# A change to a kernel

A Trainium2 kernel in raw Bass. Each change is traced through the code before it is run; then its result is given, and at the end why.

## The inputs

From the reference program:

~~~python
D_MODEL = 1024
BATCH = 1
SEQ = 1024
DEPTH = 1
PLE_DIM = 256
W_CONV = D_MODEL
CONV_GROUPS = 8
CONV_K = 31
HG_HEAD_DIM = 128
W_HGRN = D_MODEL
HG_HEADS = W_HGRN // HG_HEAD_DIM
W_MIX = W_CONV + W_HGRN
CHUNK = 64
EPS = 1e-6
W_IN_COLS = 3 * W_CONV + 4 * W_HGRN
_first_inputs = first_inputs
_narrow_inputs = first_inputs
Q_BLOCK = 128
MAX_STREAM_OFFSET = 4096
D_RNN = D_MODEL
LRU_BLOCK_W = 256
LRU_BLOCKS = D_RNN // LRU_BLOCK_W
CONV_W = 4
LRU_C = 8.0
MLA_HEADS = 16
V_HEAD = D_MODEL // MLA_HEADS
QK_NOPE = 64
QK_ROPE = 32
QK_HEAD = QK_NOPE + QK_ROPE
Q_LORA = 768
KV_LORA = 256
ROPE_THETA = 10000.0
N_BRANCH = 2
IN_SPLITS = (D_RNN, D_RNN, Q_LORA, KV_LORA, QK_ROPE, N_BRANCH * D_MODEL)
D_IN = sum(IN_SPLITS)
N_GROUPS = 4
EXPERTS_PER_GROUP = 8
N_EXPERTS = N_GROUPS * EXPERTS_PER_GROUP
TOP_K = 2
D_EXPERT = 256
MOE_BLOCK = 128
_drawn_inputs = setup_inputs
def setup_inputs(seed=0):
    out = dict(first_inputs(seed))
    for name, value in second_inputs(seed + 1).items():
        if name != "x":
            out[name + "_2"] = value
    return out
def setup_inputs(seed=0):
    import zlib
    import numpy as np
    out = dict(_drawn_inputs(seed))
    spreads = {}
    factors = {'norm_mix_g_2': 8.0,
     'w_in_2': 2.791,
     'conv_w_2': 22.648,
     'conv_b_2': 64.0,
     'lru_wa_2': 64.0,
     'lru_ba_2': 64.0,
     'lru_wx_2': 64.0,
     'lru_bx_2': 64.0,
     'lru_lambda_2': 64.0,
     'q_a_g_2': 8.0,
     'w_uq_2': 8.0,
     'kv_a_g_2': 8.0,
     'w_ukv_2': 8.0,
     'q_norm_g_2': 8.0,
     'k_norm_g_2': 8.0,
     'w_out_2': 2.752,
     'norm_ffn_g_2': 8.0,
     'router_group_w_2': 6.4,
     'router_group_b_2': 64.0,
     'router_expert_w_2': 6.262,
     'router_expert_b_2': 55.729,
     'w_gate_2': 5.892,
     'w_up_2': 5.533,
     'w_down_2': 5.532}
    for name, (base, spread) in spreads.items():
        noise = np.random.default_rng([zlib.crc32(name.encode()), seed]).standard_normal(out[name].shape)
        drawn = base * np.exp(spread * noise) if base else spread * noise
        out[name] = __import__('jax').numpy.asarray(drawn.astype(out[name].dtype))
    for name, factor in factors.items():
        out[name] = (out[name] * factor).astype(out[name].dtype)
    return out
~~~

## The kernel

This version passes the check below. Parts that the changes do not touch are left out, as marked.

~~~python
from contextlib import ExitStack
import numpy as np
import concourse.bass as bass
from concourse import mybir
from concourse.bass import ds
ALU = mybir.AluOpType
ACT = mybir.ActivationFunctionType
AX = mybir.AxisListType
F32 = mybir.dt.float32
F32R = mybir.dt.float32r
I32 = mybir.dt.int32
U8 = mybir.dt.uint8
P = 128
T = 1024
D = 1024
NT = T // P
ND = D // P
HALF = 512
CONV_K = 31
LEVELS = 7
EPS = 1e-6
# ... lines 22 to 30 left out
    before = np.triu(np.ones((P, P), np.float32), 1)
# ... lines 32 to 49 left out
def build(nc, a, out):
    ctx = ExitStack()
    with ctx:
        ctx.enter_context(nc.allow_non_contiguous_dma(reason="parameter vectors and small tables"))
        def sb(name, shape, dt=F32):
            return ctx.enter_context(nc.sbuf_tensor(name, shape, dt))
        in_use = []
        def sem(name):
            in_use.append(nc.alloc_semaphore(name))
            return in_use[-1]
# ... lines 60 to 64 left out
        PS = ctx.enter_context(nc.psum_tensor("PS", [P, 8, HALF], F32))
# ... lines 66 to 75 left out
        ident, mean, before = square[:, 0, :], square[:, 1, :], square[:, 2, :]
# ... lines 77 to 90 left out
        def split_hi(act, dst, src):
            return act.activation(dst, src, ACT.Copy)
        def split_lo(eng, dst, src, hi):
            return eng.tensor_tensor(dst, src, hi.bitcast(F32), ALU.subtract)
        def banks(b, n=2):
            return PS[:, b:b + n, :].rearrange("p b n -> p (b n)")
        def col(name, j, k=0):
            r = ROWS[name] + k
            return cols[:, ds(j, 1), r:r + 1].rearrange("p a b -> p (a b)")
        s_const = sem("s_const")
        s_rows = sem("s_rows")
# ... lines 102 to 108 stand in the diff
        s_turned_rows = sem("s_turned_rows")
        s_lb = sem("s_lb")
        s_lbexp = sem("s_lbexp")
        s_lbound = sem("s_lbound")
        s_ulo = sem("s_ulo")
        rows = part(0, (D,))
        scratch = part(1 * T, (2, D))
# ... lines 116 to 118 left out
        LN_G = part(3 * T, (D,))
        s_uhi = sem("s_uhi")
        WRAW = [part((20 + k) * T, (ND, P)) for k in range(2)]
        FIRST_COL = [0, D, 4 * D, 3 * D, 5 * D, 6 * D]
# ... lines 123 to 126 left out
        sumsq, meansq, root, rstd = (small[:, 8 * k:8 * k + 8] for k in range(4))
        lbound, lslack, t0, t1 = (small[:, 32 + 8 * k:40 + 8 * k] for k in range(4))
        SLOT = [part(k * T, (T,)) for k in range(25)]
        SQUARES = region("SQUARES", [P, T])
# ... lines 131 to 154 left out
        eps = small[:, 64:65]
        NBLK = 48
        NE, NGRP, EPG = 32, 4, 8
        xd_dram = nc.dram_tensor("xd_dram", [NE * P + 2 * T, D], F32).ap()
        y_dram = nc.dram_tensor("y_dram", [NBLK * P, D], F32).ap()
# ... lines 160 to 213 left out
        def hold(eng):
            eng.sem_inc(s_held, 1)
# ... lines 216 to 226 left out
        with nc.Block() as block:
            @block.sync
            def _(sp):
# ... lines 230 to 255 left out
                sp.dma_start(LN_G, a["ln_g"].to_broadcast([P, D])).then_inc(s_gain, 16)
# ... lines 257 to 307 left out
            def _(pe):
# ... lines 309 to 356 left out
                def scores(i, q):
                    keys, queries = KEYS[i % 2], (QDEC if q else QUERIES[i % 2])
                    if q == 0:
                        pe.wait_ge(s_olow, i)
                        pe.wait_ge(s_keys, i + 1)
                        pe.wait_ge(s_q, i + 1)
                    elif q == 1:
                        pe.wait_ge(s_oroot, i)
                        pe.wait_ge(s_qd, i + 1)
                    else:
                        pe.wait_ge(s_upd, LEVELS * i + q - 1)
                    if q in (2, 3, 4):
                        pe.wait_ge(s_amask, (LEVELS + 1) * i + (1, 3, 4)[q - 2])
                    elif q == 5:
                        pe.wait_ge(s_croot, i + 1)
                    elif q >= 6:
                        pe.wait_ge(s_amask, (LEVELS + 1) * i + q - 1)
                    for c in range(NT):
                        last = pe.matmul(SCORE_PAIR[q][:, c * P:(c + 1) * P], keys[:, c * P:(c + 1) * P],
                                         queries[:, c * P:(c + 1) * P], start=True, stop=True)
                    last.then_inc(s_aprod, 1)
# ... lines 378 to 489 left out
            @block.scalar
            def _(act):
# ... lines 492 to 498 left out
                def glu(j, h):
# ... lines 500 to 503 left out
                    act.activation(GLU[:, h * HALF:(h + 1) * HALF], PS[:, 2 + h, :], ACT.Sigmoid).then_inc(s_glu, 1)
                def evacuate(n):
# ... lines 506 to 510 left out
                    elif s == 2:
                        act.activation(FORGET[p], pair, ACT.Sigmoid)
                        act.activation(KEYS[p], pair, ACT.Sigmoid, scale=-1.0).then_inc(s_forget, 1)
                        act.drain()
                        act.activation(FORGET[p], FORGET[p], ACT.Identity, scale=lslack[:, j:j + 1],
                                       bias=lbound[:, j:j + 1]).then_inc(s_f, 1)
                        act.activation(KEYS[p], KEYS[p], ACT.Identity, scale=lslack[:, j:j + 1]).then_inc(s_keys, 1)
                    elif s == 3:
                        act.activation(QUERIES[p], pair, ACT.Silu).then_inc(s_q, 1)
                    elif s == 4:
                        act.activation(VT, pair, ACT.Copy).then_inc(s_vt, 1)
                    elif s == 5:
                        act.activation(GATE_S[p], pair, ACT.Silu).then_inc(s_gate, 1)
                def values(j):
                    act.wait_ge(s_vturn, j + 1)
                    act.activation(VALUES[j % 2], banks(0), ACT.Copy).then_inc(s_vev, 1)
                def inverse_root(v, src, done):
                    act.activation(v, src, ACT.Ln, bias=eps)
                    act.drain()
                    act.activation(v, v, ACT.Exp, scale=-0.5).then_inc(done, 1)
                def head_root(i):
                    act.wait_ge(s_oms, i + 1)
                    inverse_root(HSQ, HIGH, s_oroot)
# ... lines 534 to 539 left out
                def conv_out(c):
# ... lines 541 to 543 left out
                    act.activation(COUT[c % 2], ACC[c % 2], ACT.Silu,
                                   scale=col("cnorm_g", c), bias=col("cnorm_b", c)).then_inc(s_cout, 1)
# ... lines 546 to 548 left out
                def key_decays(i):
                    act.wait_ge(s_kdt, i + 1)
                    act.activation(KDEC, LOW, ACT.Copy).then_inc(s_kdec, 1)
                def head_square(i):
                    act.wait_ge(s_o, i + 1)
                    act.activation(HSQ, LOW, ACT.Square).then_inc(s_osq, 1)
                def root_of(m):
# ... lines 556 to 564 stand in the diff
                             banks(4 + 2 * (m % 2)).rearrange("p (c t) -> p c t", c=ND)).then_inc(s_uhi, 1)
                act.wait_ge(s_epsv, 1)
                root_of(0)
# ... lines 568 to 586 left out
                act.activation(t0, t0, ACT.Exp)
                act.activation(t1, t1, ACT.Exp)
                act.drain()
                act.nop().then_inc(s_lbexp, 1)
                for n in range(8):
# ... lines 592 to 596 left out
                    elif n % NPROJ >= 2:
# ... lines 598 to 602 left out
                for i in range(NHEAD):
                    n = NPROJ * i + 8
                    if i:
                        head_root(i - 1)
# ... lines 607 to 635 left out
                head_root(NHEAD - 1)
                for n in range(PW0 + 3, NFLAT):
                    upper(n)
            @block.gpsimd
            def _(pool):
                pool.memset(eps, EPS).then_inc(s_epsv, 1)
                for i in range(NHEAD):
                    pool.wait_ge(s_f, i + 1)
                    if i:
                        pool.wait_ge(s_state, i)
                    for m in range(1, LEVELS + 1):
                        if m > 1:
                            pool.wait_ge(s_gp, LEVELS * i + m - 1)
                        g = pairs(decays(i % 2, m - 1))
                        pool.tensor_tensor(decays(i % 2, m), g[:, :, 0], g[:, :, 1], ALU.mult).then_inc(s_gp, 1)
            @block.vector
            def _(dve):
# ... lines 653 to 657 left out
                def pad(c):
                    dve.drain()
                    for h in range(2):
                        dve.wait_ge(s_glu, 2 * c + h + 1)
                        at = CONV_K - 1 + h * HALF
                        dve.tensor_tensor(PAD[:, at:at + HALF], PS[:, h, :], GLU[:, h * HALF:(h + 1) * HALF],
# ... lines 664 to 725 left out
                                             ALU.mult).then_inc(s_ohead, 1)
                def product(t):
                    dve.wait_ge(s_proj, PW0 + t + 1)
# ... lines 729 to 735 stand in the diff
                    dve.wait_ge(s_uhi, m + 1)
                    split_lo(dve, ULO[:, :, m * P:(m + 1) * P],
                             banks(4 + 2 * (m % 2)).rearrange("p (c t) -> p c t", c=ND),
# ... lines 739 to 742 left out
                scale(0)
                scale(1)
                tokens_lo(0)
                scale(2)
                tokens_lo(1)
                scale(3)
# ... lines 749 to 751 left out
                scale(4)
                lower(1)
                scale(5)
                tokens_lo(4)
                scale(6)
                tokens_lo(5)
                scale(7)
# ... lines 759 to 761 left out
                dve.tensor_copy(cols.rearrange("p j r -> p (j r)"), PS[:, 3, 0:ND * NROWS]).then_inc(s_params, 1)
# ... lines 763 to 769 left out
                dve.nop().then_inc(s_lb, 1)
# ... lines 771 to 778 left out
                dve.reciprocal(lslack, lslack)
# ... lines 780 to 877 left out
        def stream_hi(act, n, raw, hi, land, used, done):
            act.wait_ge(land[n % NRAW], 16 * (n // NRAW) + 16)
            if n >= 2:
                act.wait_ge(used, n - 1)
# ... lines 882 to 885 left out
        with nc.Block() as block:
            @block.sync
            def _(sp):
                for n in range(4 * ND):
                    stream_load(sp, n, a["w_out"], n % (2 * ND), n // (2 * ND), W3RAW, s_w3land, s_w3lo)
                    if n == NRAW:
                        sp.wait_ge(s_pturn, 1)
                        sp.dma_start(WPP, a["w_pp"].rearrange("o (k p) n -> p (o k) n", p=P)).then_inc(s_wpp, 16)
                        sp.dma_start(FINAL_G, a["final_g"].rearrange("(o d) -> o d", o=1).to_broadcast([P, D])
                                     ).then_inc(s_wpp, 16)
            @block.tensor
            def _(pe):
                pe.wait_ge(s_ptok, 32)
                for k in range(2):
                    for m in range(NT):
                        last = pe.transpose(banks(4 + 2 * k)[:, m * P:(m + 1) * P],
                                            PTOK[m // 4][:, m % 4, k * P:(k + 1) * P], ident)
                last.then_inc(s_pturn, 1)
                pe.wait_ge(s_pfeat, 2)
                for n in range(4 * ND):
                    h, k = n // (2 * ND), n % (2 * ND)
                    pe.wait_ge(s_w3lo, n + 1)
                    if h == 0:
                        pe.wait_ge(s_blo, k + 1)
                    lhs = BHI[k // ND], BLO[k // ND]
                    for m in range(NT):
                        if h and k == 0:
                            pe.wait_ge(s_h, m + 1)
                        for i, (x, y) in enumerate(passes(lhs, (W3HI[n % 2], W3LO[n % 2]))):
                            last = pe.matmul(PS[:, m, :], x[:, k % ND, m * P:(m + 1) * P], y[:],
                                             start=(k == i == 0), stop=(k == 2 * ND - 1 and i == 2))
                        if k == 2 * ND - 1:
                            last.then_inc(s_hprod, 1)
                    if k < 2 * ND - 1:
                        last.then_inc(s_w3used, 1)
                    else:
                        pe.drain()
                        pe.nop().then_inc(s_w3used, 1)
            @block.vector
            def _(dve):
                dve.wait_ge(s_pturn, 1)
                dve.tensor_copy(PFEAT[:, 0, :], banks(4)).then_inc(s_pfeat, 1)
                dve.wait_ge(s_x3, 16)
                def sums(h):
                    for m in range(NT):
                        dve.wait_ge(s_hprod, NT * h + m + 1)
                        r = HTOK[:, m, h * HALF:(h + 1) * HALF]
                        dve.tensor_tensor(r, PS[:, m, :], r, ALU.add).then_inc(s_h, 1)
                for n in range(4 * ND):
                    if n < 2 * ND:
                        dve.wait_ge(s_bhi, n + 1)
                        c, k = n // ND, n % ND
                        split_lo(dve, BLO[c][:, k, :], BRANCH[c][:, k, :], BHI[c][:, k, :]).then_inc(s_blo, 1)
                    stream_lo(dve, n, W3RAW, W3HI, W3LO, s_w3hi, s_w3lo)
                    if n == 2 * ND:
                        sums(0)
                sums(1)
                dve.wait_ge(s_hss, 1)
                dve.tensor_scalar(meansq, sumsq, 1.0 / D, EPS, ALU.mult, ALU.add).then_inc(s_hvar, 1)
                dve.wait_ge(s_hroot, 1)
                dve.reciprocal(rstd, root)
            @block.scalar
            def _(act):
                act.wait_ge(s_pturn, 1)
                act.activation(PFEAT[:, 1, :], banks(6), ACT.Copy).then_inc(s_pfeat, 1)
                def upper(n):
                    if n == ND:
                        act.wait_ge(s_yland, 16)
                    split_hi(act, BHI[n // ND][:, n % ND, :], BRANCH[n // ND][:, n % ND, :]).then_inc(s_bhi, 1)
                upper(0)
                for n in range(4 * ND):
                    stream_hi(act, n, W3RAW, W3HI, s_w3land, s_w3used, s_w3hi)
                    if n + 1 < 2 * ND:
                        upper(n + 1)
                for m in range(NT):
                    act.wait_ge(s_h, NT + m + 1)
                    act.activation(SQUARES[:], HTOK[:, m, :], ACT.Square,
                                   accum_out=sumsq[:, m:m + 1])
                    act.drain()
                act.nop().then_inc(s_hss, 1)
                act.wait_ge(s_hvar, 1)
                act.activation(root, meansq, ACT.Sqrt).then_inc(s_hroot, 1)
# ... lines 968 to 997 left out
        def root_mean_square(act, ready, before_them, n, src):
# ... lines 999 to 1002 left out
            act.nop().then_inc(s_st[0], 1)
            act.wait_ge(s_st[1], n)
            act.activation(root, meansq, ACT.Sqrt).then_inc(s_st[2], 1)
        def reciprocal_roots(dve, n):
            dve.wait_ge(s_st[0], n)
            dve.tensor_scalar(meansq, sumsq, 1.0 / D, EPS, ALU.mult, ALU.add).then_inc(s_st[1], 1)
# ... lines 1009 to 1018 left out
        with nc.Block() as block:
            @block.sync
            def _(sp):
                for n in range(2 * ND):
                    stream_load(sp, n, a["w_pg"], n % ND, n // ND, W4RAW, s_w4land, s_w4lo)
                for m in range(NT):
                    sp.wait_ge(s_x1, m + 1)
                    sp.dma_start(x1_dram[m], HTOK[:, m, :]).then_inc(s_x1st, 16)
                sp.wait_ge(s_x1st, 16 * NT)
            @block.tensor
            def _(pe):
# ... lines 1030 to 1047 left out
                for n in range(2 * ND):
# ... lines 1049 to 1060 left out
                    else:
                        pe.drain()
                        pe.nop().then_inc(s_w4used, 1)
# ... lines 1064 to 1070 left out
            def _(act):
# ... lines 1072 to 1076 left out
                for m in range(NT):
                    act.wait_ge(s_peprod, m + 1)
                    act.activation(PETOK[:, m, :], banks(4 + 2 * (m % 2)), ACT.Copy).then_inc(s_petok, 1)
# ... lines 1080 to 1086 left out
                def gates(h):
                    for m in range(NT):
# ... lines 1089 to 1092 left out
                        act.activation(GATES[m % 2], PS[:, m, :], ACT.Sigmoid).then_inc(s_gsig, 1)
# ... lines 1094 to 1102 left out
                act.nop().then_inc(s_st[0], 1)
                act.wait_ge(s_st[1], 1)
                act.activation(root, meansq, ACT.Sqrt).then_inc(s_st[2], 1)
# ... lines 1106 to 1110 left out
            def _(dve):
# ... lines 1112 to 1175 left out
        one = small[:, 65:66]
# ... lines 1177 to 1194 left out
        with nc.Block() as block:
            @block.sync
            def _(sp):
# ... lines 1198 to 1231 left out
            def _(pe):
# ... lines 1233 to 1268 left out
            def _(act):
# ... lines 1270 to 1276 left out
                def evacuate_one(b, n):
                    act.wait_ge(s_rproj, NX * b + n + 1)
                    t, pair, later = n % 2, banks(2 * (n % 2)), not (isinstance(b, int) and b == 0)
                    if n < 2:
                        if later:
                            act.wait_ge(s_xa, 2 * b)
                        act.activation(RPAD[t][:, 3:], pair, ACT.Copy).then_inc(s_revac, 1)
# ... lines 1284 to 1292 left out
                def gates(b, t):
# ... lines 1294 to 1297 left out
                    act.activation(INP[t], banks(6), ACT.Sigmoid, bias=col("lru_bx", 2 * b + t)).then_inc(s_riev, 1)
                def block_of(b, more=True):
# ... lines 1300 to 1315 left out
                    for t in range(2):
                        act.activation(THMUL[t], THMUL[t], ACT.Sqrt, scale=2.0).then_inc(s_mroot, 1)
# ... lines 1318 to 1320 left out
                act.activation(CREC[1], CREC[1], ACT.Exp, scale=-1.0).then_inc(s_softexp, 1)
                act.wait_ge(s_soft, 2)
                act.activation(CREC[3], CREC[2], ACT.Ln).then_inc(s_softexp, 1)
# ... lines 1324 to 1330 left out
            def _(dve):
# ... lines 1332 to 1364 left out
                def body(b, more):
# ... lines 1366 to 1411 left out
                body(NB - 1, False)
# ... lines 1413 to 1421 left out
        NG, GH, NTASK = 4, 4, 4 * NT
        NPAIR = NTASK // 2
        SCALE = 96 ** -0.5
        QFEAT, KFEAT = part(0, (GH, T)), part(4 * T, (GH, T))
# ... lines 1426 to 1428 left out
        PROB = [part(11 * T + 512, (T,)), SQUARES[:]]
        VTOK = part(12 * T + 512, (NT, GH, 64))
        PROBT = [part(14 * T + 512 + 2 * k * T, (NT, 2 * P)) for k in range(2)]
        WQHI = rounded("WQHI", "arena", 14 * T + 512, [P, 6, 384])
        WKVHI = rounded("WKVHI", "arena", 16 * T + 768, [P, 2, HALF])
        QK = [part(18 * T + 512 + 768 * k, (2 * GH, 96)) for k in range(3)]
        QKSQ = part(20 * T + 768, (2 * GH, 96))
# ... lines 1436 to 1442 left out
        ROT = [part(24 * T + 512 + 256 * k, (2, 2 * GH, 16)) for k in range(2)]
# ... lines 1444 to 1447 left out
        headss = small[:, 144:208]
        rowmax = small[:, 208:210]
        rowsum = small[:, 232:264]
# ... lines 1451 to 1476 left out
        s_qms = sem("s_qms")
        s_qroot = sem("s_qroot")
        s_rot = sem("s_rot")
        s_qkturn = sem("s_qkturn")
        s_feat = sem("s_feat")
        s_score = sem("s_score")
        s_max = sem("s_max")
        s_prob = sem("s_prob")
        s_pturn7 = sem("s_pturn7")
        s_probt = sem("s_probt")
        s_probtb = sem("s_probtb")
        s_pv = sem("s_pv")
        s_y = sem("s_y")
        s_recb = sem("s_recb")
# ... lines 1491 to 1496 stand in the diff
            act.wait_ge(s_wup, 32 * g + 32)
            if k < 6:
# ... lines 1499 to 1501 left out
            act.activation(dst, src, ACT.Identity, scale=gain).then_inc(s_uphi, 1)
# ... lines 1503 to 1509 left out
        with nc.Block() as block:
            @block.sync
            def _(sp):
                def load(n):
                    if n >= NRAW:
                        sp.wait_ge(s_w6lo, n - NRAW + 1)
                    c0 = 2 * D + n // ND * NTHIRD
# ... lines 1517 to 1538 left out
                for g in range(1, NG):
# ... lines 1540 to 1543 left out
                sp.wait_ge(s_qkv, NT * NG)
                sp.dma_start(RB[:], a["w_out_2"].rearrange("o (k p) n -> p (o k) n", p=P)).then_inc(s_w8, 16)
            @block.tensor
            def _(pe):
                for n in range(3 * ND):
                    c, k = n // ND, n % ND
                    pe.wait_ge(s_w6lo, n + 1)
                    for m in range(NT):
                        if c and k == 0:
                            pe.wait_ge(s_levac, NT * (c - 1) + m + 1)
                        for i, (x, y) in enumerate(passes((U2HI, U2LO), (W6HI[n % 2], W6LO[n % 2]))):
                            last = pe.matmul(PS[:, m, 0:NTHIRD], x[:, k, m * P:(m + 1) * P], y[:],
# ... lines 1556 to 1560 left out
                    else:
                        pe.drain()
                        pe.nop().then_inc(s_w6used, 1)
# ... lines 1564 to 1572 left out
                def project(g, m):
# ... lines 1574 to 1578 left out
                    for k in range(ND):
# ... lines 1580 to 1582 left out
                        o = PS[:, m % 2, 0:384] if k < 6 else PS[:, 2 + m % 2, :]
                        for i, (x, y) in enumerate(passes((LATHI, LATLO), w)):
                            last = pe.matmul(o, x[:, k, m * P:(m + 1) * P], y, start=(k in (0, 6) and i == 0),
                                             stop=(k in (5, 7) and i == 2))
                    last.then_inc(s_qkv, 1)
# ... lines 1588 to 1594 stand in the diff
                    else:
# ... lines 1596 to 1602 stand in the diff
                    h, i = n // NT, n % NT
                    if n < 2:
                        pe.wait_ge(s_qev, NT * g + NT)
                    else:
                        pe.wait_ge(s_prob, NTASK * g + n - 1)
                    if h == 0:
                        pe.wait_ge(s_feat, NT * g + i + 1)
                    o = banks(2 * (n % 2))
                    for c0 in range(0, (i + 1) * P, HALF):
                        c1 = min(c0 + HALF, (i + 1) * P)
                        last = pe.matmul(o[:, c0:c1], QFEAT[0:96, h, i * P:(i + 1) * P], KFEAT[0:96, h, c0:c1],
                                         start=True, stop=True)
                    last.then_inc(s_score, 1)
                def probabilities_done(g, n):
                    pe.wait_ge(s_probt, NTASK * g + n + 1)
                    if late_tasks(n):
                        pe.wait_ge(s_probtb, 4 * GH * g + late_tasks(n))
                def turn(g, n):
                    i = n % NT
                    pe.wait_ge(s_prob, NTASK * g + n + 1)
# ... lines 1623 to 1629 stand in the diff
                def values(g, q):
                    h, p = divmod(q, NT // 2)
                    probabilities_done(g, 2 * q + 1)
                    if q >= 2:
                        pe.wait_ge(s_y, NPAIR * g + q - 1)
                    else:
                        pe.wait_ge(s_feat, NT * g + NT)
                    o, t = PS[:, 6 + q % 2, 0:2 * P], h // 2
                    for c in range(2 * p + 1):
                        pe.matmul(o, VTOK[:, c, 2 * t:2 * t + 2, :].rearrange("p h d -> p (h d)"),
                                  PROBT[q % 2][:, c, :], start=(c == 0), stop=False)
                    c = 2 * p + 1
                    pe.matmul(o[:, P:2 * P], VTOK[:, c, 2 * t:2 * t + 2, :].rearrange("p h d -> p (h d)"),
                              PROBT[q % 2][:, c, P:2 * P], start=False, stop=True).then_inc(s_pv, 1)
                def spread_reciprocals(g):
                    pe.wait_ge(s_recb, g + 1)
                    for t in range(2):
                        if t:
                            pe.wait_ge(s_y, NPAIR * (g + 1))
                        for i in range(NT):
                            last = pe.transpose(banks(4 + 2 * t)[:, i * P:(i + 1) * P],
                                                PROB[t][:, i * P:(i + 1) * P], ident)
                        last.then_inc(s_recmap, 1)
                for m in range(3):
                    turn_latents(m)
                for g in range(NG):
                    for m in range(NT):
                        project(g, m)
                        if g == 0 and m < 2:
                            for k in ((3, 4), (5, 6, 7))[m]:
                                turn_latents(k)
# ... lines 1661 to 1673 stand in the diff
                    spread_reciprocals(g)
            @block.scalar
            def _(act):
                def square(src, total):
                    act.activation(SQUARES[:, 0:src.shape[-1]], src, ACT.Square, accum_out=total)
                    act.drain()
                for n in range(3 * ND):
# ... lines 1681 to 1695 left out
                act.nop().then_inc(s_lss, 1)
# ... lines 1697 to 1700 left out
                def evacuate(g, m):
                    n = NT * g + m
                    qk, kv = QK[n % 3], PS[:, 2 + m % 2, :].rearrange("p (h d) -> p h d", h=GH)
# ... lines 1704 to 1706 left out
                    act.activation(qk[:, 0:GH, :].rearrange("p h d -> p (h d)"), PS[:, m % 2, 0:384], ACT.Identity,
                                   scale=latms[:, 0, m:m + 1])
                    act.activation(qk[:, GH:, 0:64], kv[:, :, 0:64], ACT.Identity, scale=latms[:, 1, m:m + 1])
                    act.activation(VTOK[:, m], kv[:, :, 64:], ACT.Identity, scale=latms[:, 1, m:m + 1]
                                   ).then_inc(s_qev, 1)
                    act.activation(qk[:, GH:, 64:96], KPE[:, m:m + 1, :].to_broadcast([P, GH, NROPE]), ACT.Copy)
                    act.drain()
                    if n:
                        act.wait_ge(s_qms, n)
                    act.activation(QKSQ, qk, ACT.Square).then_inc(s_qsq, 1)
                def features(g, m):
# ... lines 1718 to 1724 stand in the diff
                    n = NT * g + m
# ... lines 1726 to 1731 stand in the diff
                latents_hi(1)
                latents_hi(2)
                act.wait_ge(s_lrec, 1)
                for g in range(NG):
                    for m in range(NT):
                        evacuate(g, m)
                        if m >= 2:
                            features(g, m - 2)
                        head_root(g, m)
# ... lines 1741 to 1768 stand in the diff
                            up_hi(act, g + 1, k)
            @block.vector
            def _(dve):
                def latents(c):
                    for m in range(NT):
                        dve.wait_ge(s_lproj, NT * c + m + 1)
                        dve.tensor_copy(LAT[:, m, c * NTHIRD:(c + 1) * NTHIRD], PS[:, m, 0:NTHIRD]
                                        ).then_inc(s_levac, 1)
                def rotary_tables():
# ... lines 1778 to 1800 left out
                    dve.nop().then_inc(s_ang, 1)
# ... lines 1802 to 1821 left out
                dve.tensor_scalar(latms[:, 0], latss[:, 0], 1.0 / NQ, EPS, ALU.mult, ALU.add)
                dve.tensor_scalar(latms[:, 1], latss[:, 1], 1.0 / NKV, EPS, ALU.mult, ALU.add)
                dve.drain()
                dve.nop().then_inc(s_lms, 1)
                latents_lo(0)
                dve.wait_ge(s_lroot, 1)
                dve.reciprocal(latms, latms).then_inc(s_lrec, 1)
# ... lines 1829 to 1841 stand in the diff
                    dve.tensor_tensor(qk[:, GH:, :], qk[:, GH:, :], v[:, GH:].rearrange("p (h o) -> p h o", o=1)
                                      .to_broadcast([P, GH, 96]), ALU.mult)
                    dve.tensor_scalar(v[:, 0:GH], v[:, 0:GH], SCALE, None, ALU.mult)
                    dve.drain()
                    for u in range(2):
                        r = qk[:, u * GH:(u + 1) * GH, 64:96]
                        dve.tensor_tensor(r, r, GAINS[:, u:u + 1, 64:96].to_broadcast([P, GH, NROPE]), ALU.mult)
                    dve.drain()
                    x1, x2 = qk[:, :, 64:80], qk[:, :, 80:96]
                    for k, x in enumerate((x1, x2)):
                        for j, table in enumerate((COS, SIN)):
                            dve.tensor_tensor(ROT[k][:, j], x, table[:, m:m + 1, :].to_broadcast([P, 2 * GH, 16]),
# ... lines 1854 to 1858 left out
                    dve.nop().then_inc(s_rot, 1)
                def largest(g, n):
                    i = n % NT
                    w = (i + 1) * P
                    s, r = banks(2 * (n % 2)), rowmax[:, n % 2:n % 2 + 1]
                    if n >= 2:
                        dve.wait_ge(s_prob, NTASK * g + n - 1)
                    dve.wait_ge(s_score, NTASK * g + n + 1)
                    dve.memset(s[0:64, w - 64:w], -1e30)
                    dve.drain()
                    dve.tensor_reduce(r, s[:, 0:w], AX.X, ALU.max)
                    dve.drain()
                    dve.scalar_tensor_tensor(r, r, -1.0, headss[:, 8 * i + n // NT:8 * i + n // NT + 1], ALU.mult,
                                             ALU.mult).then_inc(s_max, 1)
                def turned(g, n):
                    c = min(n % NT + 1, 4)
                    dve.wait_ge(s_pturn7, NTASK * g + n + 1)
                    if n >= 4:
                        dve.wait_ge(s_pv, NPAIR * g + n // 2 - 1)
                    dve.tensor_copy(PROBT[n // 2 % 2][:, 0:c, n % 2 * P:(n % 2 + 1) * P],
                                    PS[:, 4, 0:c * P].rearrange("p (c t) -> p c t", t=P)).then_inc(s_probt, 1)
                def shares(g, q):
# ... lines 1881 to 1883 left out
                    dve.wait_ge(s_pv, NPAIR * g + q + 1)
                    at = slice(h % 2 * 64, h % 2 * 64 + 64)
# ... lines 1886 to 1900 stand in the diff
                    dve.reciprocal(rowsum, rowsum)
                    dve.drain()
                    for t in range(2):
                        rec = rowsum.rearrange("p (h m) -> p m h", h=GH)[:, :, 2 * t:2 * t + 2]
                        last = dve.tensor_copy(PROB[t].rearrange("p (m h d) -> p m h d", h=2, d=64),
# ... lines 1906 to 1908 left out
                    if g + 1 < NG:
                        for k in range(5):
                            up_lo(dve, g + 1, k)
                    shares(g, NPAIR - 1)
                    if g + 1 < NG:
                        for k in range(5, ND):
                            up_lo(dve, g + 1, k)
                    for t in range(2):
                        dve.wait_ge(s_recmap, 2 * g + t + 1)
# ... lines 1918 to 1925 left out
        NOVER = NBLK - NE
        h2_dram = nc.dram_tensor("h2_dram", [NT, P, D], F32).ap()
        list_dram = nc.dram_tensor("list_dram", [NOVER * P + 2 * T, 1], I32).ap()
        W8HI, MHI = rounded("W8HI", "arena", 0, [P, ND, D]), rounded("MHI", "arena", 8 * T, [P, ND, T])
        W8LO, MLO = rounded("W8LO", "RB", 0, [P, ND, D]), rounded("MLO", "RA", 0, [P, ND, T])
# ... lines 1931 to 1941 left out
        BLOCKAT = part(22 * T + 648, (NOVER,))
# ... lines 1943 to 1950 left out
        OFBLOCK = part(19 * T, (NOVER, NE))
        BLKF = part(19 * T + 512, (NOVER,))
# ... lines 1953 to 1961 left out
        BLKI = sb("BLKI", [P, NOVER], I32)
        USEDI = sb("USEDI", [P, 1], I32)
        SLOTI = sb("SLOTI", [P, NE], I32)
        LISTI = sb("LISTI", [P, NOVER], I32)
# ... lines 1966 to 2053 left out
        s_yg = [sem(f"s_yg{k}") for k in range(2 * NT)]
        s_sum = sem("s_sum")
        s_out = sem("s_out")
# ... lines 2057 to 2065 stand in the diff
                def load_weights(b):
                    r = b % NRW
                    if b < 2:
                        sp.wait_ge(s_h2p, NT)
                    elif b < NRW:
# ... lines 2071 to 2087 left out
                sp.dma_start(FFN_G, a["norm_ffn_g_2"].to_broadcast([P, D])).then_inc(s_wr, 16)
# ... lines 2089 to 2109 left out
                def body(i):
                    e = sp.value_load(BLKI[0:1, ds(i, 1)], min_val=0, max_val=NE - 1)
                    sp.wait_ge(s_odone, i)
                    hold(sp)
                    weights(1, e, s_oland, s_oland)
                overflow(sp, body)
# ... lines 2116 to 2119 left out
            @block.tensor
            def _(pe):
                def product(m, h, k):
                    for i, (x, y) in enumerate(passes((MHI, MLO), (W8HI, W8LO))):
                        last = pe.matmul(PS[:, 2 * (m % 2) + h, :], x[:, k, m * P:(m + 1) * P],
# ... lines 2125 to 2133 left out
                def logits(m):
# ... lines 2135 to 2137 left out
                    for k in range(ND):
                        last = pe.matmul(PS[:, 6, 0:NGRP + NE], XNT[m % 2][:, k, :], WROUTE[:, k, :],
# ... lines 2140 to 2240 left out
                def body(i):
                    pe.wait_ge(s_oxland, 16 * i)
                    transposed(banks(0), XB[0], s_oturn)
                    pe.wait_ge(s_oxt, i)
                    pe.wait_ge(s_oland, 48 * i)
                    for u in range(2):
                        for k in range(ND):
                            last = pe.matmul(PS[:, 2, u * 256:(u + 1) * 256], XTF[:, k, :], GURAW[1][:, u, k, :],
                                             start=(k == 0), stop=(k == ND - 1))
                    last.then_inc(s_ogu, 1)
                    pe.wait_ge(s_ohb, i)
                    hidden(HB[0][:, 0:256], 0, s_ohbt)
                    pe.wait_ge(s_oht, i)
                    out_of(HT[0], DOWN[1], s_odown)
                overflow(pe, body)
            @block.scalar
            def _(act):
# ... lines 2258 to 2260 left out
                def root_of(m):
# ... lines 2262 to 2264 left out
                    act.nop().then_inc(s_ss, 1)
                    act.wait_ge(s_ms, m + 1)
                    act.activation(root[:, m:m + 1], meansq[:, m:m + 1], ACT.Sqrt).then_inc(s_rt, 1)
                def features(m):
                    act.wait_ge(s_xnturn, m + 1)
                    if m >= 2:
                        act.wait_ge(s_log, m - 1)
                    act.activation(XNT[m % 2].rearrange("p c t -> p (c t)"), banks(4), ACT.Copy).then_inc(s_xnt, 1)
# ... lines 2273 to 2285 left out
                def silu(b):
# ... lines 2287 to 2289 left out
                    act.activation(HB[b % 2][:, 256:512], PS[:, 2 + b % 2, 0:256], ACT.Silu).then_inc(s_gact, 1)
                def store(b):
# ... lines 2292 to 2294 left out
                    act.activation(YB[b % 2], banks(6), ACT.Copy).then_inc(s_yb, 1)
# ... lines 2296 to 2307 left out
                for n, v in enumerate((GGRP, W1)):
                    act.wait_ge(s_gsub, n + 1)
                    act.activation(v, v, ACT.Exp).then_inc(s_gexp, 1)
# ... lines 2311 to 2320 left out
                def body(i):
                    act.wait_ge(s_oturn, i)
                    act.activation(XTF.rearrange("p k t -> p (k t)"), banks(0), ACT.Copy).then_inc(s_oxt, 1)
                    act.wait_ge(s_ogu, i)
                    act.activation(HB[0][:, 256:512], PS[:, 2, 0:256], ACT.Silu).then_inc(s_oact, 1)
                    act.wait_ge(s_odown, i)
                    act.activation(YB[0], banks(6), ACT.Copy).then_inc(s_oyb, 1)
                    act.wait_ge(s_oyb, i)
                    hold(act)
                    act.dma_start(y_dram[ds(i * P + NE * P, P), :], YB[0]).then_inc(s_oyst, 16)
                    act.wait_ge(s_oyst, 16 * i)
                    hold(act)
                    act.sem_inc(s_odone, 1)
# ... lines 2334 to 2336 left out
            def _(pool):
# ... lines 2338 to 2340 left out
                pool.dma_start(list_dram[0:NOVER * P].rearrange("(b p) o -> p (b o)", p=P), LISTI[:]).then_inc(s_zlist, 16)
# ... lines 2342 to 2377 left out
                pool.dma_start(LISTI[:], list_dram[0:NOVER * P].rearrange("(b p) o -> p (b o)", p=P)).then_inc(s_listed, 16)
# ... lines 2379 to 2395 left out
                def body(i):
                    pool.wait_ge(s_odone, i)
                    hold(pool)
                    gather(XB[0], LISTI[:, ds(i, 1)], s_oxland)
# ... lines 2400 to 2408 left out
            def _(dve):
# ... lines 2410 to 2416 left out
                def sums(m):
                    dve.wait_ge(s_h2p, m + 1)
                    for h in range(2):
                        r = RC[:, m, h * HALF:(h + 1) * HALF]
                        dve.tensor_tensor(r, PS[:, 2 * (m % 2) + h, :], r, ALU.add).then_inc(s_h2, 1)
# ... lines 2422 to 2435 left out
                def choose(n):
# ... lines 2437 to 2464 left out
                    dve.nop().then_inc(s_pick, 1)
                def rows(n):
# ... lines 2467 to 2479 left out
                    dve.nop().then_inc(s_rows8, 1)
                def slots_used():
# ... lines 2482 to 2485 left out
                    dve.nop().then_inc(s_slots, 1)
# ... lines 2487 to 2498 left out
                def queues():
# ... lines 2500 to 2515 left out
                    dve.nop().then_inc(s_listrows, 1)
# ... lines 2517 to 2528 left out
                    dve.nop().then_inc(s_blk, 1)
# ... lines 2530 to 2546 left out
                def hidden(b):
# ... lines 2548 to 2551 left out
                    dve.tensor_copy(HT[b % 2].rearrange("p k t -> p (k t)"), PS[:, 4, at:at + 256]).then_inc(s_hte, 1)
# ... lines 2553 to 2587 left out
                def body(i):
                    dve.wait_ge(s_oact, i)
                    hold(dve)
                    dve.tensor_tensor(HB[0][:, 0:256], HB[0][:, 256:512], PS[:, 2, 256:512], ALU.mult
                                      ).then_inc(s_ohb, 1)
                    dve.wait_ge(s_ohbt, i)
                    hold(dve)
                    dve.tensor_copy(HT[0].rearrange("p k t -> p (k t)"), PS[:, 4, 0:256]).then_inc(s_oht, 1)
# ... lines 2596 to 2620 left out
~~~

## The check

Each version is built for the chip and then run in the instruction-level simulator with its race detector on. The run must end, and the outputs must be finite and agree with the reference within bounds. A version can fail by a data race, a semaphore race, a deadlock, NaN or inf, wrong values, a read of memory that it has not written, or a refusal by the build. The simulator fills memory that was never written with NaN and refuses most reads of bytes that still belong to an earlier tile.

## Change 1, to the kernel above

~~~diff
--- before.py
+++ after.py
@@ -102,7 +102,7 @@
         s_x = [sem(f"s_xtile{m}") for m in range(NT)]
         s_zero = sem("s_zero")
         s_gain = sem("s_gain")
-        s_rstd = sem("s_rstd")
+        s_root = sem("s_root")
         s_scaled = sem("s_scaled")
         s_turned = sem("s_turned")
         s_params = sem("s_params")
@@ -556,9 +556,8 @@
                     act.wait_ge(s_x[m], 16)
                     act.activation(scratch[:, m % 2, :], xtile[:, m, :], ACT.Square, accum_out=sumsq[:, m:m + 1])
                     act.drain()
-                    act.activation(root[:, m:m + 1], sumsq[:, m:m + 1], ACT.Ln, scale=1.0 / D, bias=eps)
-                    act.drain()
-                    act.activation(rstd[:, m:m + 1], root[:, m:m + 1], ACT.Exp, scale=-0.5).then_inc(s_rstd, 1)
+                    act.activation(root[:, m:m + 1], sumsq[:, m:m + 1], ACT.Sqrt, scale=1.0 / D, bias=eps
+                                   ).then_inc(s_root, 1)
                 def tokens_hi(m):
                     act.wait_ge(s_turned, m + 1)
                     split_hi(act, UHI[:, :, m * P:(m + 1) * P],
@@ -729,7 +728,9 @@
                     dve.scalar_tensor_tensor(GATES3[t], banks(2 * (t % 2)), col("b_pw2", t), GATES3[t],
                                              ALU.add, ALU.mult).then_inc(s_cgated, 1)
                 def scale(m):
-                    dve.wait_ge(s_rstd, m + 1)
+                    dve.wait_ge(s_root, m + 1)
+                    dve.reciprocal(rstd[:, m:m + 1], root[:, m:m + 1])
+                    dve.drain()
                     dve.scalar_tensor_tensor(xtile[:, m, :], xtile[:, m, :], rstd[:, m:m + 1], LN_G, ALU.mult,
                                              ALU.mult).then_inc(s_scaled, 1)
                 def tokens_lo(m):
@@ -1491,6 +1492,8 @@
         s_recmap = sem("s_recmap")
         s_shared = sem("s_shared")
         s_merged = sem("s_merged")
+        def head_banks(m):
+            return 4 + 2 * (m % 2) if m < 6 else 6
         def late_tasks(n):
             return n // NT * 4 + max(0, n % NT - 3)
         def up_hi(act, g, k):
@@ -1588,7 +1591,9 @@
                 def turn_heads(g, m):
                     n = NT * g + m
                     pe.wait_ge(s_rot, n + 1)
-                    if m >= 2:
+                    if m >= 6:
+                        pe.wait_ge(s_feat, n)
+                    elif m >= 2:
                         pe.wait_ge(s_feat, n - 1)
                     elif g:
                         pe.wait_ge(s_shared, 2 * g)
@@ -1596,7 +1601,7 @@
                         pe.wait_ge(s_latlo, NT)
                     for u in range(2):
                         for h in range(GH):
-                            last = pe.transpose(PS[0:96, 4 + 2 * (m % 2) + u, h * P:(h + 1) * P],
+                            last = pe.transpose(PS[0:96, head_banks(m) + u, h * P:(h + 1) * P],
                                                 QK[n % 3][:, u * GH + h, :], ident)
                     last.then_inc(s_qkturn, 1)
                 def scores(g, n):
@@ -1623,7 +1628,7 @@
                     if n:
                         probabilities_done(g, n - 1)
                     else:
-                        pe.wait_ge(s_feat, NT * g + NT - 1)
+                        pe.wait_ge(s_feat, NT * g + NT - 3)
                     for c in range(i + 1):
                         last = pe.transpose(banks(4)[:, c * P:(c + 1) * P], PROB[n % 2][:, c * P:(c + 1) * P], ident)
                     last.then_inc(s_pturn7, 1)
@@ -1661,13 +1666,14 @@
                         if m >= 2:
                             turn_heads(g, m - 2)
                     scores(g, 0)
+                    scores(g, 1)
                     turn_heads(g, 6)
-                    scores(g, 1)
-                    turn_heads(g, 7)
                     for n in range(NTASK):
-                        if 2 <= n + 1 < NTASK:
-                            scores(g, n + 1)
+                        if n + 2 < NTASK:
+                            scores(g, n + 2)
                         turn(g, n)
+                        if n == 0:
+                            turn_heads(g, 7)
                         if n and n % 2 == 0:
                             values(g, n // 2 - 1)
                     values(g, NPAIR - 1)
@@ -1718,7 +1724,7 @@
                     act.wait_ge(s_qkturn, NT * g + m + 1)
                     for u, dst in enumerate((QFEAT, KFEAT)):
                         last = act.activation(dst[0:96, :, m * P:(m + 1) * P],
-                                              PS[0:96, 4 + 2 * (m % 2) + u, :].rearrange("p (h t) -> p h t", h=GH),
+                                              PS[0:96, head_banks(m) + u, :].rearrange("p (h t) -> p h t", h=GH),
                                               ACT.Identity, scale=nope[0:96, u:u + 1])
                     last.then_inc(s_feat, 1)
                 def head_root(g, m):
@@ -1726,6 +1732,29 @@
                     act.wait_ge(s_qms, n + 1)
                     v = headss[:, 8 * m:8 * m + 8]
                     act.activation(v, v, ACT.Sqrt).then_inc(s_qroot, 1)
+                def exponential(g, n):
+                    i = n % NT
+                    w = (i + 1) * P
+                    act.wait_ge(s_max, NTASK * g + n + 1)
+                    if n >= 2:
+                        act.wait_ge(s_pturn7, NTASK * g + n - 1)
+                    elif g:
+                        act.wait_ge(s_recmap, 2 * g)
+                    act.activation(PROB[n % 2][:, 0:w], banks(2 * (n % 2))[:, 0:w], ACT.Exp,
+                                   scale=headss[:, 8 * i + n // NT:8 * i + n // NT + 1],
+                                   bias=rowmax[:, n % 2:n % 2 + 1], accum_out=rowsum[:, n:n + 1])
+                    act.drain()
+                    act.nop().then_inc(s_prob, 1)
+                def late_chunks(g, n):
+                    i = n % NT
+                    if i < 4:
+                        return
+                    act.wait_ge(s_pturn7, NTASK * g + n + 1)
+                    if n >= 4:
+                        act.wait_ge(s_pv, NPAIR * g + n // 2 - 1)
+                    act.activation(PROBT[n // 2 % 2][:, 4:i + 1, n % 2 * P:(n % 2 + 1) * P],
+                                   PS[:, 5, 0:(i - 3) * P].rearrange("p (c t) -> p c t", t=P),
+                                   ACT.Copy).then_inc(s_probtb, 1)
                 latents_hi(0)
                 act.wait_ge(s_lms, 1)
                 act.activation(latms, latms, ACT.Sqrt).then_inc(s_lroot, 1)
@@ -1741,28 +1770,15 @@
                         if g == 0 and m < 2:
                             for k in ((3, 4), (5, 6, 7))[m]:
                                 latents_hi(k)
-                    features(g, 6)
-                    features(g, 7)
                     for n in range(NTASK):
-                        i = n % NT
-                        w = (i + 1) * P
-                        act.wait_ge(s_max, NTASK * g + n + 1)
-                        if n >= 2:
-                            act.wait_ge(s_pturn7, NTASK * g + n - 1)
-                        elif g:
-                            act.wait_ge(s_recmap, 2 * g)
-                        act.activation(PROB[n % 2][:, 0:w], banks(2 * (n % 2))[:, 0:w], ACT.Exp,
-                                       scale=headss[:, 8 * i + n // NT:8 * i + n // NT + 1],
-                                       bias=rowmax[:, n % 2:n % 2 + 1], accum_out=rowsum[:, n:n + 1])
-                        act.drain()
-                        act.nop().then_inc(s_prob, 1)
-                        if i >= 4:
-                            act.wait_ge(s_pturn7, NTASK * g + n + 1)
-                            if n >= 4:
-                                act.wait_ge(s_pv, NPAIR * g + n // 2 - 1)
-                            act.activation(PROBT[n // 2 % 2][:, 4:i + 1, n % 2 * P:(n % 2 + 1) * P],
-                                           PS[:, 5, 0:(i - 3) * P].rearrange("p (c t) -> p c t", t=P),
-                                           ACT.Copy).then_inc(s_probtb, 1)
+                        exponential(g, n)
+                        if n == 0:
+                            features(g, 6)
+                        elif n == 1:
+                            features(g, 7)
+                        if n:
+                            late_chunks(g, n - 1)
+                    late_chunks(g, NTASK - 1)
                     if g + 1 < NG:
                         for k in range(ND):
                             act.wait_ge(s_pv, NPAIR * g + (NPAIR - 1 if k < 5 else NPAIR))
@@ -1829,13 +1845,16 @@
                 latents_lo(1)
                 latents_lo(2)
                 dve.wait_ge(s_trig, 1)
-                def heads(g, m):
+                def head_sums(g, m):
                     n = NT * g + m
-                    v, qk = headss[:, 8 * m:8 * m + 8], QK[n % 3]
+                    v = headss[:, 8 * m:8 * m + 8]
                     dve.wait_ge(s_qsq, n + 1)
                     dve.tensor_reduce(v, QKSQ, AX.X, ALU.add)
                     dve.drain()
                     dve.tensor_scalar(v, v, 1.0 / 96, EPS, ALU.mult, ALU.add).then_inc(s_qms, 1)
+                def heads(g, m):
+                    n = NT * g + m
+                    v, qk = headss[:, 8 * m:8 * m + 8], QK[n % 3]
                     dve.wait_ge(s_qroot, n + 1)
                     dve.reciprocal(v, v)
                     dve.drain()
@@ -1886,15 +1905,19 @@
                     v = SIG1[h // 2][at, 2 * p * P:2 * (p + 1) * P]
                     dve.tensor_tensor(v, v, PS[at, 6 + q % 2, 0:2 * P], ALU.mult).then_inc(s_y, 1)
                 for g in range(NG):
-                    for m in range(NT):
+                    for m in range(NT - 1):
+                        head_sums(g, m)
                         heads(g, m)
                         if g == 0 and m < 2:
                             for k in ((3, 4), (5, 6, 7))[m]:
                                 latents_lo(k)
                     largest(g, 0)
+                    head_sums(g, NT - 1)
+                    largest(g, 1)
+                    heads(g, NT - 1)
                     for n in range(NTASK):
-                        if n + 1 < NTASK:
-                            largest(g, n + 1)
+                        if n + 2 < NTASK:
+                            largest(g, n + 2)
                         turned(g, n)
                         if n % 2 and n >= 3:
                             shares(g, (n - 3) // 2)
@@ -2057,9 +2080,10 @@
         BATCHES = (0, 4), (4, 6), (6, 8)
         def overflow(eng, body):
             used = eng.value_load(USEDI[0:1, 0:1], min_val=0, max_val=NOVER)
-            with eng.Fori(1, NOVER) as i:
-                with eng.If(i < used):
-                    body(i)
+            with eng.If(used > 1):
+                with eng.Fori(1, NOVER) as i:
+                    with eng.If(i < used):
+                        body(i)
         with nc.Block() as block:
             @block.sync
             def _(sp):
~~~

### Trace

1. The hunks, in order.
   - `s_rstd` becomes `s_root`. ACT writes `root` by one Sqrt, and `scale(m)` on DVE adds a reciprocal and a drain.
   - `head_banks(m)` puts heads 6 and 7 both in banks 6–7. `turn_heads` waits change for m>=6.
   - `turn` at n=0 waits `s_feat` for NT-3 instead of NT-1.
   - PE issues `scores` two ahead, and `turn_heads(g, 7)` follows `turn(g, 0)`.
   - ACT: `exponential`, `late_chunks`; features 6 and 7 move behind exponentials 0 and 1, and late chunks lag one task.
   - DVE: `heads` is split into `head_sums` and `heads`; `largest` runs two ahead.
   - `overflow` gains an outer `If(used > 1)`.

2. First hunk. ACT drains after the `accum_out=sumsq` write, then computes sqrt(sumsq/D + eps) into `root[:, m]` and increments `s_root`. `act.wait_ge(s_epsv, 1)` precedes `root_of(0)`, so eps is written. DVE waits `s_root` for m+1, writes `rstd[:, m]`, drains, and the scalar_tensor_tensor reads it. Is the drain needed? The Trainium skill's VectorE page says a [P,1] scalar written by the preceding DVE op is read stale without separation; `dve.drain()` stands between. `root` is small[16:24], `rstd` small[24:32], disjoint. ACT's read of `xtile` precedes the increment, so the in-place scaling is ordered. The value is 1/sqrt instead of exp(-0.5 ln): the same quantity.

3. Banks for heads. m=4 takes 4–5, m=5 takes 6–7, m=6 and 7 take 6–7. Can m=6 overwrite m=5 unread? g=0: n=6, `pe.wait_ge(s_feat, n)` asks 6, meaning features 0..5 are done. m=7 asks 7, so features 6 has read. `features` increments on its second activation, ACT being FIFO, and uses the same `head_banks`. m=2..5 still ask n-1, so features m-2 is done. Closed.

4. `turn(g, 0)` writes bank 4 and asks `s_feat` 5: features 0..4 are done. Head 4 was the last in banks 4–5, head 5 being in 6–7. The old NT-1 reflected head 6 in bank 4, which is gone. Closed by `head_banks`.

5. `values(g, 0)` writes bank 6 and `values(g, 1)` bank 7. Heads 7 sits there until features 7. Both have q<2 and wait `s_feat` NT*g+NT = 8, so the reads are over. For later groups, heads 0 and 1 still wait `s_shared` 2g.

6. Scores two ahead. `scores(g, 0)` and `scores(g, 1)` use banks 0–1 and 2–3; both wait `s_qev` 8, after the last evacuation reads of the projection banks (the qk reads come earlier on ACT). n=1 also waits feat 2. `scores(2)` reuses banks 0–1 and waits `s_prob` 1, the drained exponential 0. n=17 waits `s_prob` 16, exponential 15 done. n=31 waits 30. For h=0, i=6 asks feat 7 and i=7 asks feat 8. These are in PE iterations 4 and 5, after `turn_heads(7)`.

7. `largest` two ahead: `rowmax` slot n%2 is rewritten after `s_prob` >= n-1, so exponential n-2 has read it. Its memset and reduce follow `s_score` n+1. Exponential n waits `s_max` n+1. For g>0, n<2, the scores wait on `s_qev` of this group, which ACT issues after the previous group's exponentials. Closed.

8. Deadlock at the group start? DVE: heads 0..6, `largest(0)`, sums 7, `largest(1)`, heads 7. ACT: evacuate 7, features 5, `head_root(7)`, exponential 0.
   - `head_root(7)` needs `s_qms` 8, from sums 7, behind `largest(0)`, needing `s_score` 1. PE issues scores 0 after `turn_heads(5)`, needing only heads 5, feat 4 and evacuate 7, all ahead of `head_root(7)`.
   - heads 7 needs `s_qroot` 8 and, ahead of it, `s_score` 2: scores 1 needs feat 2. Met.
   - PE then runs `turn_heads(6)` (rot 7, feat 6), scores 2 (prob 1), turn 0 (prob 1, feat 5), `turn_heads(7)` (rot 8, feat 7). Feat 7 is from ACT features 6, after exponential 0. Features 7 needs qkturn 8, after exponential 1, whose `s_max` 2 is ahead of heads 7. No cycle.

9. The steady trip n=12. ACT exponential 12 needs `s_max` 13 and `s_pturn7` 11. DVE `largest(12)` is in iteration 10, needing prob 11 and score 13. PE issues scores 12 in iteration 10 with prob 11, after turn 9, which needed `late_tasks(8)`=4 and probt 9. Late chunks 11 (count none: i=3) return. At n=13 ACT then does late chunks 12: `s_pturn7` 13, from turn 12, needing prob 13, probt 12 and `late_tasks(11)`=4. None needs late chunks 12. turn 13 asks `late_tasks(12)`=5, supplied there. Is `s_pv` 5 in that copy reachable? It is values 4, in PE iteration 10. Last trip: `late_chunks(g, 31)` runs after the loop, values 15 asks 16 late copies, and four heads by four tasks give 16.

10. Buffers. `PROB[n%2]` is rewritten after `s_pturn7` n-1, turn n-2. Late copies read bank 5 and turn n+1 waits on them. `PROBT` lies at 14T+512..18T+512, QK at 18T+512..20T+768, QKSQ at 20T+768, so early exponentials and turned copies do not meet head 7's data. WQHI and WKVHI overlap `PROBT`, but turn 0 follows all projections on PE. PROB[0] (11T+512..12T+512) and SQUARES coexist with the rotary tables across groups, since those are read again in g+1. Weight loads for the next group have left-out gates; not judged.

11. Split heads: `evacuate` waits `s_qms` n before rewriting QKSQ, and `head_sums` drains its reduce before that increment. heads 7 uses headss 56..63, while exponentials 0 and 1 read columns 0 and 8. QK[7%3] is not rewritten before n=10. Each heads call has one matching sums call. Closed.

12. `overflow`: with used 0 or 1 the old loop ran no body; with used 2..15 the outer branch enters and the inner test still selects i<used. Every engine loads the same `USEDI`, so the semaphore counts agree. The comparison form resembles `i < used`; builder limits on nesting cannot be tested from printed lines.

13. No fault follows from the printed lines. The riskiest new access is PE's head 7 transposes into banks 6–7 between head 6 and values 0, closed by `pe.wait_ge(s_feat, n)` and `pe.wait_ge(s_feat, NT * g + NT)`. The left-out weight-load gates and nested control flow remain small risks; a pass is forecast.

Verdict before the run: it passes the check (chance of passing: 83 in 100).

### Result

The version passed the check. It also gave the right result on a Trainium2 chip.

## Why change 1 passed

A near version was refused by the build:

~~~text
AssertionError: tensor_scalar on nc.gpsimd: op0=pow and op1=bypass must each be one of bypass, add, subtract, mult, max, min, is_equal, is_gt, is_ge, is_le, is_lt, the Pool engine's TENSOR_SCALAR op set (neuron-cc: NCC_IXCG966 "Instruction engine check failed (Pool)"; a bit-vector op pair is a Vector-engine-only form there, NCC_IBIR766). not_equal and the bit-vector ops run on nc.vector.tensor_scalar; divide, pow, mod and abs_max on neither engine's tensor_scalar
  line 2638, in kernel: build(nc, aps, out)
  line 638, in build: @block.gpsimd
  line 645, in _: pool.tensor_scalar(rstd[:, m:m + 1], meansq[:, m:m + 1], -0.5, None, ALU.pow).then_inc(s_rstd, 1)
~~~

From that version to this one (the hunks that bear on the fault; 4 others are left out):

~~~diff
--- before.py
+++ after.py
@@ -558,5 +557,6 @@
                     act.activation(scratch[:, m % 2, :], xtile[:, m, :], ACT.Square, accum_out=sumsq[:, m:m + 1])
                     act.drain()
-                    act.nop().then_inc(s_sumsq, 1)
+                    act.activation(root[:, m:m + 1], sumsq[:, m:m + 1], ACT.Sqrt, scale=1.0 / D, bias=eps
+                                   ).then_inc(s_root, 1)
                 def tokens_hi(m):
                     act.wait_ge(s_turned, m + 1)
@@ -639,9 +639,4 @@
             def _(pool):
                 pool.memset(eps, EPS).then_inc(s_epsv, 1)
-                for m in range(NT):
-                    pool.wait_ge(s_sumsq, m + 1)
-                    pool.tensor_scalar(meansq[:, m:m + 1], sumsq[:, m:m + 1], 1.0 / D, EPS, ALU.mult, ALU.add)
-                    pool.drain()
-                    pool.tensor_scalar(rstd[:, m:m + 1], meansq[:, m:m + 1], -0.5, None, ALU.pow).then_inc(s_rstd, 1)
                 for i in range(NHEAD):
                     pool.wait_ge(s_f, i + 1)
@@ -734,5 +729,7 @@
                                              ALU.add, ALU.mult).then_inc(s_cgated, 1)
                 def scale(m):
-                    dve.wait_ge(s_rstd, m + 1)
+                    dve.wait_ge(s_root, m + 1)
+                    dve.reciprocal(rstd[:, m:m + 1], root[:, m:m + 1])
+                    dve.drain()
                     dve.scalar_tensor_tensor(xtile[:, m, :], xtile[:, m, :], rstd[:, m:m + 1], LN_G, ALU.mult,
                                              ALU.mult).then_inc(s_scaled, 1)
@@ -1682,10 +1679,4 @@
                     values(g, NPAIR - 1)
                     spread_reciprocals(g)
-            @block.gpsimd
-            def _(pool):
-                for n in range(NG * NT):
-                    v = headss[:, 8 * (n % NT):8 * (n % NT) + 8]
-                    pool.wait_ge(s_qms, n + 1)
-                    pool.tensor_scalar(v, v, -0.5, None, ALU.pow).then_inc(s_qroot, 1)
             @block.scalar
             def _(act):
@@ -1737,4 +1728,9 @@
                                               ACT.Identity, scale=nope[0:96, u:u + 1])
                     last.then_inc(s_feat, 1)
+                def head_root(g, m):
+                    n = NT * g + m
+                    act.wait_ge(s_qms, n + 1)
+                    v = headss[:, 8 * m:8 * m + 8]
+                    act.activation(v, v, ACT.Sqrt).then_inc(s_qroot, 1)
                 def exponential(g, n):
                     i = n % NT
@@ -1849,12 +1846,17 @@
                 latents_lo(2)
                 dve.wait_ge(s_trig, 1)
-                def heads(g, m):
+                def head_sums(g, m):
                     n = NT * g + m
-                    v, qk = headss[:, 8 * m:8 * m + 8], QK[n % 3]
+                    v = headss[:, 8 * m:8 * m + 8]
                     dve.wait_ge(s_qsq, n + 1)
                     dve.tensor_reduce(v, QKSQ, AX.X, ALU.add)
                     dve.drain()
                     dve.tensor_scalar(v, v, 1.0 / 96, EPS, ALU.mult, ALU.add).then_inc(s_qms, 1)
+                def heads(g, m):
+                    n = NT * g + m
+                    v, qk = headss[:, 8 * m:8 * m + 8], QK[n % 3]
                     dve.wait_ge(s_qroot, n + 1)
+                    dve.reciprocal(v, v)
+                    dve.drain()
                     dve.tensor_tensor(qk[:, GH:, :], qk[:, GH:, :], v[:, GH:].rearrange("p (h o) -> p h o", o=1)
                                       .to_broadcast([P, GH, 96]), ALU.mult)
~~~

The reciprocal root could most easily have broken. It is `act.activation(root[:, m:m + 1], sumsq[:, m:m + 1], ACT.Sqrt, scale=1.0 / D, bias=eps`, counted by `s_root`, then on the Vector engine `dve.reciprocal(rstd[:, m:m + 1], root[:, m:m + 1])` and `dve.drain()` before `scalar_tensor_tensor` takes `rstd` as a per-partition scalar. The VectorE page of the Trainium skill reports such a scalar read stale when nothing separates the two instructions; what happens without this drain is not run.

The near version raised to a power on Pool: `pool.tensor_scalar(rstd[:, m:m + 1], meansq[:, m:m + 1], -0.5, None, ALU.pow)`. The message refuses `op0=pow` there and says that `pow` is on neither engine's `tensor_scalar`. That rule comes from the message. The second use, on `headss`, breaks the same rule, though the build stopped at the first.

Here both powers are gone: `head_root` does the square root on ScalarE and `heads` the reciprocal and drain. ScalarE issues every `head_root(g, m)` before `exponential(g, 0)`, and `head_sums(g, NT - 1)` stands behind `largest(g, 0)`, whose `scores(g, 0)` needs nothing from that exponential, so no cycle closes. In the bank change, `pe.wait_ge(s_feat, n)` keeps head 7 off head 6.

The trace in hindsight. The forecast was right. Step 2 closed the statistic with the drain, step 3 the shared banks and step 8 the order at the group start; their counts hold when redone. Step 12 is incomplete: it lists "with used 2..15", while `max_val=NOVER` with NOVER = 48 - 32 = 16 allows 16 too, where the inner test holds for i = 1 to 15. The result settles step 12's doubt about nested control flow for the build. Step 10 rested on left-out lines for the next group's weight gates and the place of the rotary tables; the passing run shows no fault there for these inputs.

To carry over. When an inverse root moves between engines, check that each operation is in the target engine's set for that instruction, and that a drain or a wait separates a [P,1] result from the next Vector instruction that uses it as a scalar.
